# A change to a kernel

A Trainium2 kernel in Tile for eight cores. Each change is traced through the code before it is run; then its result is given, and at the end why.

## The inputs

From the reference program:

~~~python
D_MODEL = 1024
BATCH = 1
SEQ = 256
DEPTH = 2
GRID_W = 64
CTX_LEN = 256
N_MIXERS = 3
N_MOD = 6
EPS = 1e-6
S5_GROUP = 16
S5_GROUPS = D_MODEL // S5_GROUP
S5_STATE = 64
N_DIRS = 2
DT_MIN = 1e-3
DT_MAX = 1e-1
POOL_WINDOWS = (2, 4, 8, 16)
POOL_GROUPS = len(POOL_WINDOWS)
POOL_WIDTH = D_MODEL // POOL_GROUPS
FNET_GROUPS = 4
FNET_WIDTH = D_MODEL // FNET_GROUPS
D_FF = 2816
N_EXPERTS = 8
TOP_K = 2
D_FF_EXPERT = 3584
N_S5_LAYERS = (DEPTH - 1) // N_MIXERS + 1
N_POOL_LAYERS = (DEPTH - 2) // N_MIXERS + 1
N_FNET_LAYERS = (DEPTH - 3) // N_MIXERS + 1
N_DENSE_LAYERS = (DEPTH + 1) // 2
N_MOE_LAYERS = DEPTH // 2
kernel_name = "hybrid_s5_pool_fourier_moe_dit"
~~~

The reference program's inputs, by name, type and shape, before any split over the cores:

~~~text
x: bfloat16 [1, 256, 1024]
c: bfloat16 [1, 1024]
ctx: bfloat16 [1, 256, 1024]
c_ctx: bfloat16 [1024]
ada_w: bfloat16 [2, 1024, 6144]
ada_b: bfloat16 [2, 6144]
norm_mix: bfloat16 [2, 1024]
norm_ffn: bfloat16 [2, 1024]
norm_final: bfloat16 [1024]
s5_lambda_re: bfloat16 [1, 2, 64, 64]
s5_lambda_im: bfloat16 [1, 2, 64, 64]
s5_log_step: bfloat16 [1, 2, 64]
s5_b_re: bfloat16 [1, 2, 64, 64, 16]
s5_b_im: bfloat16 [1, 2, 64, 64, 16]
s5_c_re: bfloat16 [1, 2, 64, 16, 64]
s5_c_im: bfloat16 [1, 2, 64, 16, 64]
s5_d: bfloat16 [1, 1024]
s5_glu_w: bfloat16 [1, 1024, 1024]
s5_glu_b: bfloat16 [1, 1024]
pool_w: bfloat16 [1, 4, 256, 256]
pool_b: bfloat16 [1, 1024]
pool_scale: bfloat16 [1, 1024]
fnet_w: bfloat16 [0, 1024, 1024]
fnet_b: bfloat16 [0, 1024]
ffn_w_gate: bfloat16 [1, 1024, 2816]
ffn_w_up: bfloat16 [1, 1024, 2816]
ffn_w_down: bfloat16 [1, 2816, 1024]
moe_router: bfloat16 [1, 1024, 8]
moe_w_gate: bfloat16 [1, 8, 1024, 3584]
moe_w_up: bfloat16 [1, 8, 1024, 3584]
moe_w_down: bfloat16 [1, 8, 3584, 1024]
~~~

## The kernel

This version passes the check below. Parts that the changes do not touch are left out, as marked.

~~~python
import contextlib
import numpy as np
import ml_dtypes
import concourse.bass as bass
from concourse import mybir
DBG = None
BF = mybir.dt.bfloat16
F32 = mybir.dt.float32
ALU = mybir.AluOpType
ACTF = mybir.ActivationFunctionType
S3 = ("core_a", "core_b", "hbm")
EPS = 1e-6
def input_shard_spec():
    g = (None, None, S3)
    return {
        "s5_lambda_re": g + (None,),
        "s5_lambda_im": g + (None,),
        "s5_log_step": g,
        "s5_b_re": g + (None, None),
        "s5_b_im": g + (None, None),
        "s5_c_re": g + (None, None),
        "s5_c_im": g + (None, None),
# ... lines 23 to 32 left out
def _consts():
    kk = np.tile(np.concatenate([7.0 - np.arange(8), [1.0, 8.0, 0.5], 8.0 * np.arange(64)]), (128, 1))
    kk[64:, 0:8] = np.arange(8)
    f32 = kk.astype(np.float32)
    iota = np.tile(np.arange(256), (128, 1))
    ident = np.eye(128)
# ... lines 39 to 62 left out
def kernel(tc, ins, outs):
    nc = tc.nc
    V, A, PL, T, SP = nc.vector, nc.scalar, nc.gpsimd, nc.tensor, nc.sync
    out = outs[0]
    dep = mybir.DependencyInfo(mybir.DependencyClass.Sync, mybir.DependencyReason.DATA)
    def after(i, m):
        tc.add_manual_dep(i.ins, m.ins.name, dep, reason="pace")
        return i
    def dump(name, ap):
        if DBG is None:
            return
        t = nc.dram_tensor("dbg_" + name, list(ap.shape), ap.dtype, kind="Internal")
        DBG[name] = "dbg_" + name
        SP.dma_start(out=t[:] if len(ap.shape) == 1 else t[:], in_=ap)
    pid_sp = SP.partition_id()
# ... lines 78 to 82 left out
    m4_d = nc.inline_tensor(np.ascontiguousarray(np.tile(np.eye(32), (4, 4)).astype(np.float32)), name="cst_m4")
# ... lines 84 to 91 left out
    ):
        def psa(shape=(128, 512), dt=F32):
            return PSA.tile(list(shape), dt, name="pa", tag="pa")
        def psb(shape=(128, 1024), dt=F32):
            return PSB.tile(list(shape), dt, name="pb", tag="pb")
        cur = {"A": 57344, "B": 114688, "G": 43008, "W": 28672}
        def ralloc(reg, shape, dt, name):
            n = int(np.prod(shape[1:])) * (4 if dt == F32 else 2)
            t = R.tile(list(shape), dt, name=name, tag=name, offset=cur[reg])
            cur[reg] += (n + 31) // 32 * 32
            lim = {"A": 114688, "B": 172032, "G": 57344, "W": 43008}[reg]
            assert cur[reg] <= lim, (name, cur[reg])
            return t
        def ct(shape, dt, name, off):
            return C.tile(list(shape), dt, name=name, tag=name, offset=off)
        def pt(shape, dt, name):
            return P.tile(list(shape), dt, name=name, tag=name)
        RB0 = RBP.tile([128, 2048], BF, name="RB0")
        RB1 = RBP.tile([128, 2048], BF, name="RB1")
        adag = RBP.tile([128, 8, 18], F32, name="adag")
# ... lines 112 to 115 left out
        ident = cb[:, 0:128]
# ... lines 117 to 119 left out
        ones = cb[:, 896:1024]
        es = contextlib.ExitStack()
        cc = es.enter_context(tc.collective(replica_groups=[list(range(8))], shared_outs=[RB0[:], RB1[:], adag[:]], sems=8))
        def ag(dst, src, i, pat, rearr=False):
            kw = {"rearrange": pat} if rearr else {"repeat": pat}
            inc = cc.remote_dma_broadcast_einops(dst, src, remote_sem=cc.sems[i], **kw)
            return cc.wait_inc(cc.sems[i], inc, acquire=[dst])
        ccol = pt([128, 2, 8], BF, "ccol")
        lam = ralloc("G", [8, 2, 128], BF, "lam")
# ... lines 129 to 137 left out
        SP.dma_start(out=lst[:], in_=ins["s5_log_step"][0].rearrange("d g -> g d"))
        SP.dma_start(out=lam[:, 0, :].rearrange("g (d p) -> g d p", d=2), in_=ins["s5_lambda_re"][0].rearrange("d g p -> g d p"))
        SP.dma_start(out=lam[:, 1, :].rearrange("g (d p) -> g d p", d=2), in_=ins["s5_lambda_im"][0].rearrange("d g p -> g d p"))
        A.dma_start(out=cb[:, 0:128], in_=cb_d[:, 0:128])
        A.dma_start(out=cf[:], in_=cf_d[:])
        A.activation(dum2[:], mhalf[:], ACTF.Exp)
        X = ralloc("B", [128, 4, 1024], BF, "X")
        SP.dma_start(out=X[0:64], in_=ins["ctx"][0].rearrange("(p s) n -> p s n", s=4))
        SP.dma_start(out=ccol[:, 0, :], in_=ins["c_ctx"][:].rearrange("(p k) -> p k", k=8))
        SP.dma_start(out=ccol[:, 1, :], in_=ins["c"][0].rearrange("(p k) -> p k", k=8))
# ... lines 148 to 152 left out
        SP.dma_start(out=X[64:128], in_=ins["x"][0].rearrange("(p s) n -> p s n", s=4))
        wm = ralloc("A", [128, 8, 2, 128], BF, "wm")
        awv = [ins["ada_w"][l].rearrange("(p k) n -> p k n", k=8) for l in range(2)]
        SP.dma_start(out=wm[:, :, 0, :], in_=awv[0][:, :, bass.ds(pid_sp * 128, 128)])
        SP.dma_start(out=wm[:, :, 1, :], in_=awv[0][:, :, bass.ds(pid_sp * 128 + 1024, 128)])
        rowt = pt([1, 3, 128], BF, "rowt")
        SP.dma_start(out=rowt[:, 0, :], in_=ins["ada_b"][0:1, bass.ds(pid_sp * 128, 128)])
        SP.dma_start(out=rowt[:, 1, :], in_=ins["ada_b"][0:1, bass.ds(pid_sp * 128 + 1024, 128)])
        SP.dma_start(out=rowt[:, 2, :], in_=ins["norm_mix"][0:1, bass.ds(pid_sp * 128, 128)])
        SP.dma_start(out=cb[:, 128:1024], in_=cb_d[:, 128:1024])
        csh = ralloc("B", [128, 480], BF, "csh")
        SP.dma_start(out=csh[:], in_=cs_d[:])
        SP.dma_start(out=dcolb[:], in_=ins["s5_d"][0].rearrange("(p o) -> p o", o=1))
        awb = ralloc("A", [128, 2, 8, 768], BF, "awb")
        for l in (0,):
            for h in range(2):
                SP.dma_start(out=awb[:, l, :, 384 * h : 384 * h + 384], in_=awv[l][:, :, bass.ds(pid_sp * 768 + 384 * h, 384)])
        vr = ralloc("G", [53, 128], BF, "vr")
        for l in range(2):
            SP.dma_start(out=vr[41 + 6 * l : 47 + 6 * l], in_=ins["ada_b"][l, bass.ds(pid_sp * 768, 768)].rearrange("(t p) -> t p", p=128))
        SP.dma_start(out=vr[0:8], in_=ins["norm_mix"][1].rearrange("(k p) -> k p", p=128))
        SP.dma_start(out=vr[8:24], in_=ins["norm_ffn"][:].rearrange("l (k p) -> (l k) p", p=128))
        SP.dma_start(out=vr[24:32], in_=ins["pool_b"][0].rearrange("(k p) -> k p", p=128))
        SP.dma_start(out=vr[32:40], in_=ins["pool_scale"][0].rearrange("(k p) -> k p", p=128))
        SP.dma_start(out=vr[40:41], in_=ins["s5_glu_b"][:])
        for l in (1,):
            for h in range(2):
                SP.dma_start(out=awb[:, l, :, 384 * h : 384 * h + 384], in_=awv[l][:, :, bass.ds(pid_sp * 768 + 384 * h, 384)])
        gluw = ct([128, 8, 128], BF, "gluw", 5632)
        SP.dma_start(out=gluw[:], in_=ins["s5_glu_w"][0].rearrange("(k p) n -> p k n", p=128))
        wfg = ralloc("B", [128, 8, 352], BF, "wfg")
        wfu = ralloc("B", [128, 8, 352], BF, "wfu")
        wfd = ralloc("B", [128, 3, 1024], BF, "wfd")
        SP.dma_start(out=wfg[:], in_=ins["ffn_w_gate"][0].rearrange("(k p) n -> p k n", p=128))
        poolw = pt([128, 8, 256], BF, "poolw")
        r9f = pt([128, 8, 8], BF, "r9f")
# ... lines 189 to 191 left out
        wg, wu, wd = [None] * 4, [None] * 4, [None] * 4
        def load_gu(i, up, qs, m=None):
            wl, src, base, nm = (wu, usrc, 57344, "wu%d") if up else (wg, gsrc, 0, "wg%d")
            if wl[i] is None:
                wl[i] = R.tile([128, 8, 896], BF, name=nm % i, tag=nm % i, offset=base + 14336 * i)
            t = wl[i]
            for a_, b_ in qs:
                d_ = SP.dma_start(out=t[:, a_:b_], in_=src[:, a_:b_, 896 * i : 896 * i + 896])
                if m is not None:
                    after(d_, m)
        FULL = ((0, 4), (4, 8))
        def load_d(p):
            t = R.tile([128, 28, 256], BF, name="wd%d" % p, tag="wd%d" % p, offset=114688 + 14336 * p)
            for a_ in (0, 14):
                SP.dma_start(out=t[:, a_ : a_ + 14], in_=dsrc[:, a_ : a_ + 14, 256 * p : 256 * p + 256])
            wd[p] = t
        onef = ct([128, 128], F32, "onef", 17408)
        V.memset(onef[:], 1.0)
        def rsq(dst, src, n, shape):
            V.tensor_scalar(dst, src, 1.0 / n, EPS, ALU.mult, ALU.add)
            PL.tensor_tensor(dst, dst, mhalf[:].to_broadcast(shape), ALU.pow)
        def warm(n):
            wt_ = psa()
            for _ in range(n):
                T.matmul(wt_[:], ident, cb[:, 0:512], start=True, stop=True)
        ms = contextlib.ExitStack()
        ms.enter_context(tc.manual_schedule(engines={mybir.EngineType.PE, mybir.EngineType.Activation, mybir.EngineType.DVE, mybir.EngineType.SP}))
# ... lines 219 to 233 left out
        _n = [0]
        def small():
            _n[0] += 1
            return sm[:, _n[0] - 1, :]
# ... lines 238 to 242 left out
        E = ralloc("G", [128, 8, 10], F32, "E")
# ... lines 244 to 246 left out
        A.activation(th, a_, ACTF.Tanh, scale=0.5)
        sct = pt([128, 2, 8], F32, "sct")
        A.activation(sct[:], ccol[:], ACTF.Tanh, scale=0.5)
        MG = 12582912.0
        TPI = 6.283185
# ... lines 252 to 254 left out
        prs = ralloc("G", [128, 2, 8, 11], F32, "prs")
        def phase(E_, ph_, pr_, k0, k1):
            n = k1 - k0
            E_.tensor_tensor(ph_[:, 0], yb.unsqueeze(2).to_broadcast([128, 8, n]), kk[:, k0:k1].unsqueeze(1).to_broadcast([128, 8, n]), ALU.mult)
            E_.tensor_scalar(ph_[:, 1], ph_[:, 0], 0.25, None, ALU.add)
            E_.tensor_scalar(pr_[:], ph_[:], MG, -MG, ALU.add, ALU.add)
            E_.tensor_tensor(ph_[:], ph_[:], pr_[:], ALU.subtract)
# ... lines 262 to 264 left out
        scb = pt([128, 8], BF, "scb")
# ... lines 266 to 277 left out
        PW = ralloc("G", [128, 2, 8, 9], F32, "PW")
# ... lines 279 to 312 left out
        Bp = ralloc("A", [128, 2, 8, 8, 16], BF, "Bp")
        def bx(t):
            return t.unsqueeze(2).to_broadcast([128, 8, 8, 16])
        rot = ct([128, 2, 8, 64], BF, "rot", 0)
# ... lines 317 to 321 left out
        ss0 = pt([128, 4], F32, "ss0")
        xo = ralloc("B", [128, 4, 128], BF, "xo")
        V.tensor_copy(xo[:], X[:, :, bass.ds(pid_v * 128, 128)])
        for s in range(3):
            A.activation(sqs[:, s % 2, :], X[:, s, :], ACTF.Square, accum_out=ss0[:, s : s + 1])
        for i in range(2):
            V.tensor_tensor(m1[:], Px[:, 0], bx(Bb[:, i]), ALU.mult)
            V.tensor_tensor(m2[:], Px[:, 1], bx(Bb[:, 1 - i]), ALU.mult)
            V.tensor_tensor(Bp[:, i], m1[:], m2[:], ALU.subtract if i == 0 else ALU.add)
            if i == 0:
                sqv = ralloc("B", [128, 1024], BF, "sqv")
                V.scalar_tensor_tensor(sqv[:], X[:, 3, :], 1.0, X[:, 3, :], ALU.mult, ALU.mult, accum_out=ss0[:, 3:4])
        inv0 = pt([128, 4], F32, "inv0")
        rsq(inv0[:], ss0[:], 1024, [128, 4])
        A.activation(rot[:].rearrange("p a g k -> p (a g k)"), ph[:].rearrange("p a g k -> p (a g k)"), ACTF.Sin, scale=TPI)
        rs_, rc_ = rot[:, 0], rot[:, 1]
        Asc = ct([128, 8, 64], F32, "Asc", 2048)
# ... lines 339 to 350 left out
        CY = ralloc("B", [128, 2, 8, 8, 16], BF, "CY")
# ... lines 352 to 354 left out
        pn2 = ralloc("A", [128, 8, 8, 16], BF, "pn2")
        def cy(E_, n1, n2, i):
            E_.tensor_tensor(n1[:], Px[:, 0, :, rev], bx(C1[:, i]), ALU.mult)
            E_.tensor_tensor(n2[:], Px[:, 1, :, rev], bx(C1[:, 1 - i]), ALU.mult)
            E_.tensor_tensor(CY[:, i], n1[:], n2[:], ALU.add if i == 0 else ALU.subtract)
        cy(PL, pn1, pn2, 1)
        pm = psa((128, 384))
# ... lines 362 to 370 left out
        for q in range(2):
            pb = psb((128, 4, 2, 128), BF)
            for g in range(4):
                for i in range(2):
                    T.transpose(pb[:, g, i, :], Bp[:, i, 4 * q + g].rearrange("p k h -> p (k h)"), ident)
            A.activation(BpT[:, 4 * q : 4 * q + 4].rearrange("p g i c -> p (g i c)"), pb[:].rearrange("p g i c -> p (g i c)"), ACTF.Copy)
        u = ralloc("G", [128, 8, 4, 16], BF, "u")
        for s in range(4):
            V.scalar_tensor_tensor(u[:, :, s, :], xo[:, s, :].rearrange("p (g h) -> p g h", g=8), inv0[:, s : s + 1], modc[:, 1].rearrange("p (g h) -> p g h", g=8), ALU.mult, ALU.mult)
        V.tensor_tensor(u[:], u[:], modc[:, 2].rearrange("p (g h) -> p g h", g=8).unsqueeze(2).to_broadcast([128, 8, 4, 16]), ALU.add)
        U = ct([128, 8, 64], BF, "U", 4096)
# ... lines 382 to 392 left out
        G = ralloc("A", [128, 2, 8, 64], BF, "G")
        H = ralloc("W", [128, 2, 8, 32], BF, "H")
        ysb = [ralloc("W", [32, 8, 4, 16], BF, "ysb%d" % q) for q in range(2)]
        cy(V, n1, n2, 0)
        for i in range(2):
# ... lines 398 to 422 left out
        pv = psa((128, 53), BF)
        T.transpose(pv[:], vr[:], ident[0:53, 0:53])
        vc = pt([128, 53], F32, "vc")
        V.tensor_copy(vc[:], pv[:])
        pa_ = psa((128, 12))
        for l in range(2):
            for t in range(6):
                for k in range(8):
                    T.matmul(pa_[:, 6 * l + t : 6 * l + t + 1], awb[:, l, k, 128 * t : 128 * t + 128], scb[:, k : k + 1], start=(k == 0), stop=(k == 7))
        adao = pt([128, 12], F32, "adao")
        adi = V.tensor_tensor(adao[:], pa_[:], vc[:, 41:53], ALU.add)
        ag(adag[:, :, 0:12], adao[:], 0, "R p f -> S p R f")
        after(SP.dma_start(out=wfu[:], in_=ins["ffn_w_up"][0].rearrange("(k p) n -> p k n", p=128)), adi)
        after(SP.dma_start(out=wfd[:, 0:2], in_=ins["ffn_w_down"][0, 0:256].rearrange("(k p) n -> p k n", p=128)), adi)
        after(SP.dma_start(out=wfd[0:96, 2], in_=ins["ffn_w_down"][0, 256:352]), adi)
# ... lines 438 to 444 left out
        for i in range(2):
# ... lines 446 to 455 left out
        warm(4)
# ... lines 457 to 469 left out
        zi = A.activation(z[:], pz[:].rearrange("p t c -> p c t"), ACTF.Gelu_apprx_tanh)
        zall = RB0[:].rearrange("p (r t) -> p r t", r=8)
        ag(zall, z[:].rearrange("p c t -> p (c t)"), 1, "R p f -> S p R f")
        after(SP.dma_start(out=poolw[:], in_=ins["pool_w"][0].rearrange("g (k p) n -> p (g k) n", p=128)), zi)
        after(SP.dma_start(out=r9f[:], in_=ins["moe_router"][0].rearrange("(k p) e -> p k e", p=128)), zi)
        after(SP.dma_start(out=cb[:, 1024:1280], in_=cb_d[:, 1024:1280]), zi)
        load_gu(0, False, ((0, 2),), zi)
        xT = ct([128, 64, 4], F32, "xT", 7680)
        px = psa((128, 4, 64), BF)
        for s in range(4):
            T.transpose(px[:, s, :], xo[64:128, s, :], ident[64:128, 64:128])
        V.tensor_copy(xT[:], px[:].rearrange("p s c -> p c s"))
        ada = pt([128, 2, 48], F32, "ada")
        for l in range(2):
            V.tensor_copy(ada[:, l].rearrange("p (r t) -> p r t", r=8), adag[:, :, 6 * l : 6 * l + 6])
        wcols = pt([128, 3, 8], F32, "wcols")
# ... lines 486 to 494 left out
        FT = [(0, 128), (128, 128), (256, 96)]
        def fold(E_, wt, k):
            if E_ is A:
                A.activation(wt[:, k], wt[:, k], ACTF.Copy, scale=wcols[:, 0, k : k + 1])
            else:
                V.tensor_scalar(wt[:, k], wt[:, k], wcols[:, 0, k : k + 1], None, ALU.mult)
# ... lines 501 to 507 left out
        for k in range(3):
            fold(V, wfg, k)
        for k in range(1):
            fold(A, wfu, k)
        warm(2)
        pg = psa((128, 256))
# ... lines 514 to 520 left out
        hi_ = V.scalar_tensor_tensor(h1b[:], gq[:], gm0h[:], xT[:].rearrange("p c s -> p (c s)"), ALU.mult, ALU.add)
        hall = RB1[:].rearrange("p (r t) -> p r t", r=8)
        ag(hall, h1b[:], 2, "R p f -> S p R f")
        load_gu(0, False, ((2, 5), (5, 8)), hi_)
        load_gu(1, False, FULL, hi_)
        A.activation(dum2[:], gt[:, 0:1], ACTF.Silu)
        for f, (o, n) in enumerate(FT):
            V.tensor_copy(bcol[0:n, f::3], pbias[0:n, f::3])
        for k in range(3, 8):
            fold(V, wfg, k)
        for k in range(1, 5):
            fold(A, wfu, k)
        for k in range(5, 8):
            fold(V, wfu, k)
        gp = pt([128, 2, 8], F32, "gp")
        V.tensor_tensor(gp[:, 0], ada[:, 1, 16:24], vc[:, 32:40], ALU.mult)
        V.tensor_tensor(gp[:, 1], gp[:, 0], vc[:, 24:32], ALU.mult)
        gpb = pt([128, 2, 8], BF, "gpb")
        V.tensor_copy(gpb[:], gp[:])
# ... lines 540 to 543 left out
        gbr = ralloc("B", [128, 1024], BF, "gbr")
# ... lines 545 to 552 left out
        INV = ct([128, 256], F32, "INV", 14848)
# ... lines 554 to 559 left out
        p2s = []
        def gu(f, i, p2):
            o, n = FT[f]
            for k in range(8):
                T.matmul(p2[0:n, i, :], (wfg, wfu)[i][:, k, o : o + n], hall[:, k, :], start=(k == 0), stop=(k == 7))
# ... lines 565 to 567 left out
        for tt in range(2):
# ... lines 569 to 574 left out
        for tt in range(2):
# ... lines 576 to 580 left out
        for tt in range(2):
# ... lines 582 to 588 left out
        for f, p2 in enumerate((p0, p1, pt2)):
            n = FT[f][1]
            g_ = C.tile([128, 2, 256], BF, name="gu_%d" % f, tag="gu_%d" % f, offset=(5632, 6656, 18944)[f])
# ... lines 592 to 598 left out
        pds = [psa((128, 2, 256)) for _ in range(4)]
        def down(m, f):
            o, n = FT[f]
            T.matmul(pds[m // 2][:, m % 2], wfd[0:n, f, m * 128 : m * 128 + 128], act[0:n, f], start=(f == 0), stop=(f == 2))
# ... lines 603 to 615 left out
        load_gu(2, False, ((0, 4),), fi_)
# ... lines 617 to 626 left out
        pr2 = psb((128, 1024))
# ... lines 628 to 633 left out
        warm(4)
# ... lines 635 to 641 left out
        for tt in range(2):
# ... lines 643 to 648 left out
        h2i = V.tensor_copy(h2o[:], ph2[:])
        h2 = RB1[:].rearrange("p (t c) -> p t c", t=2)
        ag(RB1[:].rearrange("p (t r c) -> p t r c", t=2, r=8), h2o[:], 4, "R p t f -> S p t R f")
        load_gu(2, False, ((4, 6),), h2i)
        xb = pt([128, 18], F32, "xb")
        jk = ct([128, 2, 128], BF, "jk", 6656)
        for tt in range(2):
# ... lines 656 to 662 left out
        for tt in range(2):
            T.matmul(plp[:, 8 * tt : 8 * tt + 8], h2T[:, 128 * tt : 128 * tt + 128], R9o[:], start=True, stop=True)
        xbi = V.tensor_copy(xb[:, 2:18], plp[:])
        ag(adag[:], xb[:], 7, "R p f -> S p R f")
        load_gu(2, False, ((6, 8),), xbi)
# ... lines 668 to 675 left out
        for k in range(8):
            g = k // 2
            V.scalar_tensor_tensor(poolw[:, k], poolw[:, k], wcols[:, 1, k : k + 1], pr2[:, 256 * g : 256 * g + 256], ALU.mult, ALU.mult)
# ... lines 679 to 687 left out
        warm(4)
# ... lines 689 to 692 left out
        ssl = pt([128, 18], F32, "ssl")
# ... lines 694 to 696 left out
        hb = ct([128, 2, 1024], BF, "hb", 10752)
        V.tensor_tensor(hb[:, 0], h2[:, 0], gbr[:], ALU.add)
        pmw = ct([128, 2, 4, 128], BF, "pmw", 0)
        for tt in range(2):
            V.tensor_scalar(pmw[:, tt], poolm, iv2[:, tt : tt + 1], None, ALU.mult)
        plt_ = ct([128, 8, 256], BF, "plt", 4096)
        pmx = [psb((128, 1024)) for _ in range(2)]
        for q in range(4):
            pp = psa((128, 2, 256))
# ... lines 706 to 712 left out
            if q == 1:
                V.tensor_tensor(hb[:, 1], h2[:, 1], gbr[:], ALU.add)
        PR9 = pt([128, 2, 8, 8], BF, "PR9")
        V.tensor_copy(PR9[:, 0], ppr[:])
        V.tensor_tensor(PR9[:, 1], ppr[:], PR9[:, 0], ALU.subtract)
        lgc = pt([128, 2, 8], F32, "lgc")
        V.tensor_tensor(lgc[:], ssl[:, 2:18].rearrange("p (t e) -> p t e", t=2), rb[:, 8:16].unsqueeze(1).to_broadcast([128, 2, 8]), ALU.add)
        h3 = ct([128, 2, 1024], BF, "h3", 15872)
        for tt in range(2):
            for g in range(4):
                cs = slice(256 * g, 256 * g + 256)
                for kq in range(2):
                    T.matmul(pmx[tt][:, cs], plt_[:, 2 * g + kq, 128 * tt : 128 * tt + 128], poolw[:, 2 * g + kq, :], start=(kq == 0), stop=False)
                T.matmul(pmx[tt][:, cs], ident, hb[:, tt, cs], start=False, stop=True)
        pl9 = [psa((128, 8)) for _ in range(2)]
        for tt in range(2):
            n = 0
            for k in range(8):
                for v in range(2):
                    T.matmul(pl9[tt][:], plt_[:, k, 128 * tt : 128 * tt + 128], PR9[:, v, k], start=(n == 0), stop=(n == 15))
                    n += 1
        ss3 = pt([128, 2], F32, "ss3")
        scr3 = ct([128, 1024], BF, "scr3", 0)
        for tt in range(2):
            V.tensor_copy(h3[:, tt], pmx[tt][:])
            A.activation(scr3[:], pmx[tt][:], ACTF.Square, accum_out=ss3[:, tt : tt + 1])
            V.tensor_tensor(lgc[:, tt], pl9[tt][:], lgc[:, tt], ALU.add)
        iv3 = pt([128, 2], F32, "iv3")
        rsq(iv3[:], ss3[:], 1024, [128, 2])
        lg = pt([128, 2, 9], F32, "lg")
        for tt in range(2):
# ... lines 744 to 747 left out
        for tt in range(2):
# ... lines 749 to 753 left out
        ppos = psa((128, 4))
# ... lines 755 to 759 left out
        Pi = ct([128, 2, 256], BF, "Pi", 6144)
# ... lines 761 to 766 left out
        for tt in range(2):
# ... lines 768 to 773 left out
        for tt in range(2):
            V.tensor_scalar(Pw[:, tt], iota, rt[:, 4, tt : tt + 1], rt[:, 2, tt : tt + 1], ALU.is_equal, ALU.mult)
        pgs = [psa((128, 2, 256)) for _ in range(4)]
        xs = ct([128, 8, 256], BF, "xs", 0)
        for q in range(4):
# ... lines 779 to 782 left out
            for j in range(2):
                k = 2 * q + j
                if j == 0:
# ... lines 786 to 793 left out
        def dmm(o, l, r_, **kw):
            i_ = T.matmul(o.shape_from_register(sr1), l, r_.shape_from_register(sr1), **kw)
            tc.add_manual_dep(i_.ins, mv1.ins.name, ndep, reason="shape")
            return i_
        for p in range(4):
            load_d(p)
        pwt = poolw[:, 0:2]
        ppw = psb((128, 2, 256), BF)
        for sl_ in range(2):
# ... lines 803 to 809 left out
        am = ct([128, 28, 256], BF, "am", 4096)
# ... lines 811 to 822 left out
        nf4 = R.tile([128, 256], BF, name="nf4", tag="nf4", offset=57344)
        for q in range(4):
            SP.dma_start(out=nf4[32 * q : 32 * q + 32], in_=ins["norm_final"][256 * q : 256 * q + 256].partition_broadcast(32))
        m4 = R.tile([128, 128], F32, name="m4", tag="m4", offset=57856)
        SP.dma_start(out=m4[:], in_=m4_d[:])
        mo = R.tile([128, 8, 2, 4, 32], BF, name="mo", tag="mo", offset=0)
        yT = R.tile([128, 4, 2, 256], BF, name="yT", tag="yT", offset=4096)
        yb_ = R.tile([128, 4, 2, 2, 128], BF, name="yb", tag="yb", offset=8192)
        def fin_a(q):
            for j in range(2):
                m = 2 * q + j
                if j == 0:
                    V.tensor_scalar(yT[:, q, j], pgs[q][:, j], ada[:, 1, 40 + m : 41 + m], None, ALU.mult)
                else:
                    A.activation(yT[:, q, j], pgs[q][:, j], ACTF.Copy, scale=ada[:, 1, 40 + m : 41 + m])
            tp = psb((128, 2, 2, 128), BF)
            for j in range(2):
                for sl_ in range(2):
                    T.transpose(tp[:, j, sl_], yT[:, q, j, 128 * sl_ : 128 * sl_ + 128], ident)
            V.tensor_copy(yb_[:, q], tp[:])
        def fin_b(q):
            po = psb((128, 2, 256))
            for j in range(2):
                for sl_ in range(2):
                    T.matmul(po[:, j], yb_[:, q, j, sl_], pwt[:, sl_], start=(sl_ == 0), stop=(sl_ == 1))
            ov = mo[:, :, :, q, :].rearrange("p s h f -> p h s f")
            iv_ = po[:].rearrange("p h (s f) -> p h s f", s=8)
            V.tensor_copy(ov[:, 0], iv_[:, 0])
            A.activation(ov[:, 1], iv_[:, 1], ACTF.Copy)
        for q in range(4):
            for j in range(2):
                for f in range(28):
                    dmm(pgs[q][:, j], wd[q][:, f, 128 * j : 128 * j + 128], am[:, f], start=(f == 0), stop=(f == 27))
# ... lines 856 to 863 left out
        ph4 = [psa((128, 128)) for _ in range(2)]
        for h in range(2):
            T.matmul(ph4[h][:], ident, h3o[:, 128 * h : 128 * h + 128], start=True, stop=False)
        warm(4)
# ... lines 868 to 870 left out
        scr4 = R.tile([128, 256], BF, name="scr4", tag="scr4", offset=58368)
        h4o = R.tile([128, 256], BF, name="h4o", tag="h4o", offset=58880)
        ss4 = pt([128, 2], F32, "ss4")
        for h in range(2):
            A.activation(scr4[:, 128 * h : 128 * h + 128], ph4[h][:], ACTF.Square, accum_out=ss4[:, h : h + 1])
        psf = psa((128, 2))
        T.matmul(psf[:], m4[:], ss4[:], start=True, stop=True)
        st4 = pt([128, 2], F32, "st4")
        V.tensor_copy(st4[:], psf[:])
        iv4 = pt([128, 1], F32, "iv4")
        V.tensor_tensor(iv4[:], st4[:, 0:1], st4[:, 1:2], ALU.add)
        rsq(iv4[:], iv4[:], 1024, [128, 1])
# ... lines 883 to 892 left out
~~~

## The check

Each version is built for the chip and then run in the instruction-level simulator with its race detector on. The run must end, and the outputs must be finite and agree with the reference within bounds. A version can fail by a data race, a semaphore race, a deadlock, NaN or inf, wrong values, a read of memory that it has not written, or a refusal by the build. The simulator fills memory that was never written with NaN and refuses most reads of bytes that still belong to an earlier tile. Tile gives a tile its slot at its first write; tiles of one tag take their slots in the order in which the code first writes them, while other ready work may be reordered; a deadlock over slots is found when the kernel is built.

## Change 1, to the kernel above

~~~diff
--- before.py
+++ after.py
@@ -119,7 +119,7 @@
         tri = cb[:, 768:896]
         ones = cb[:, 896:1024]
         es = contextlib.ExitStack()
-        cc = es.enter_context(tc.collective(replica_groups=[list(range(8))], shared_outs=[RB0[:], RB1[:], adag[:]], sems=8))
+        cc = es.enter_context(tc.collective(replica_groups=[list(range(8))], shared_outs=[RB0[:], RB1[:], adag[:]], sems=9))
         def ag(dst, src, i, pat, rearr=False):
             kw = {"rearrange": pat} if rearr else {"repeat": pat}
             inc = cc.remote_dma_broadcast_einops(dst, src, remote_sem=cc.sems[i], **kw)
@@ -164,26 +164,29 @@
         SP.dma_start(out=csh[:], in_=cs_d[:])
         SP.dma_start(out=dcolb[:], in_=ins["s5_d"][0].rearrange("(p o) -> p o", o=1))
         awb = ralloc("A", [128, 2, 8, 768], BF, "awb")
-        for l in (0,):
-            for h in range(2):
-                SP.dma_start(out=awb[:, l, :, 384 * h : 384 * h + 384], in_=awv[l][:, :, bass.ds(pid_sp * 768 + 384 * h, 384)])
         vr = ralloc("G", [53, 128], BF, "vr")
-        for l in range(2):
+        def lawb(l, h):
+            SP.dma_start(out=awb[:, l, :, 384 * h : 384 * h + 384], in_=awv[l][:, :, bass.ds(pid_sp * 768 + 384 * h, 384)])
+        def lvb(l):
             SP.dma_start(out=vr[41 + 6 * l : 47 + 6 * l], in_=ins["ada_b"][l, bass.ds(pid_sp * 768, 768)].rearrange("(t p) -> t p", p=128))
+        lawb(0, 0)
+        lvb(0)
+        lvb(1)
         SP.dma_start(out=vr[0:8], in_=ins["norm_mix"][1].rearrange("(k p) -> k p", p=128))
+        lawb(0, 1)
         SP.dma_start(out=vr[8:24], in_=ins["norm_ffn"][:].rearrange("l (k p) -> (l k) p", p=128))
         SP.dma_start(out=vr[24:32], in_=ins["pool_b"][0].rearrange("(k p) -> k p", p=128))
+        lawb(1, 0)
         SP.dma_start(out=vr[32:40], in_=ins["pool_scale"][0].rearrange("(k p) -> k p", p=128))
         SP.dma_start(out=vr[40:41], in_=ins["s5_glu_b"][:])
-        for l in (1,):
-            for h in range(2):
-                SP.dma_start(out=awb[:, l, :, 384 * h : 384 * h + 384], in_=awv[l][:, :, bass.ds(pid_sp * 768 + 384 * h, 384)])
+        lawb(1, 1)
         gluw = ct([128, 8, 128], BF, "gluw", 5632)
         SP.dma_start(out=gluw[:], in_=ins["s5_glu_w"][0].rearrange("(k p) n -> p k n", p=128))
         wfg = ralloc("B", [128, 8, 352], BF, "wfg")
         wfu = ralloc("B", [128, 8, 352], BF, "wfu")
         wfd = ralloc("B", [128, 3, 1024], BF, "wfd")
         SP.dma_start(out=wfg[:], in_=ins["ffn_w_gate"][0].rearrange("(k p) n -> p k n", p=128))
+        SP.dma_start(out=wfu[:], in_=ins["ffn_w_up"][0].rearrange("(k p) n -> p k n", p=128))
         poolw = pt([128, 8, 256], BF, "poolw")
         r9f = pt([128, 8, 8], BF, "r9f")
         gsrc = ins["moe_w_gate"][0, 0].rearrange("(k p) n -> p k n", p=128)
@@ -322,17 +325,12 @@
         ss0 = pt([128, 4], F32, "ss0")
         xo = ralloc("B", [128, 4, 128], BF, "xo")
         V.tensor_copy(xo[:], X[:, :, bass.ds(pid_v * 128, 128)])
-        for s in range(3):
+        for s in range(4):
             A.activation(sqs[:, s % 2, :], X[:, s, :], ACTF.Square, accum_out=ss0[:, s : s + 1])
         for i in range(2):
             V.tensor_tensor(m1[:], Px[:, 0], bx(Bb[:, i]), ALU.mult)
             V.tensor_tensor(m2[:], Px[:, 1], bx(Bb[:, 1 - i]), ALU.mult)
             V.tensor_tensor(Bp[:, i], m1[:], m2[:], ALU.subtract if i == 0 else ALU.add)
-            if i == 0:
-                sqv = ralloc("B", [128, 1024], BF, "sqv")
-                V.scalar_tensor_tensor(sqv[:], X[:, 3, :], 1.0, X[:, 3, :], ALU.mult, ALU.mult, accum_out=ss0[:, 3:4])
-        inv0 = pt([128, 4], F32, "inv0")
-        rsq(inv0[:], ss0[:], 1024, [128, 4])
         A.activation(rot[:].rearrange("p a g k -> p (a g k)"), ph[:].rearrange("p a g k -> p (a g k)"), ACTF.Sin, scale=TPI)
         rs_, rc_ = rot[:, 0], rot[:, 1]
         Asc = ct([128, 8, 64], F32, "Asc", 2048)
@@ -357,6 +355,8 @@
             E_.tensor_tensor(n1[:], Px[:, 0, :, rev], bx(C1[:, i]), ALU.mult)
             E_.tensor_tensor(n2[:], Px[:, 1, :, rev], bx(C1[:, 1 - i]), ALU.mult)
             E_.tensor_tensor(CY[:, i], n1[:], n2[:], ALU.add if i == 0 else ALU.subtract)
+        inv0 = pt([128, 4], F32, "inv0")
+        rsq(inv0[:], ss0[:], 1024, [128, 4])
         cy(PL, pn1, pn2, 1)
         pm = psa((128, 384))
         for k in range(8):
@@ -374,6 +374,20 @@
                 for i in range(2):
                     T.transpose(pb[:, g, i, :], Bp[:, i, 4 * q + g].rearrange("p k h -> p (k h)"), ident)
             A.activation(BpT[:, 4 * q : 4 * q + 4].rearrange("p g i c -> p (g i c)"), pb[:].rearrange("p g i c -> p (g i c)"), ACTF.Copy)
+        pv = psa((128, 53), BF)
+        T.transpose(pv[:], vr[:], ident[0:53, 0:53])
+        vc = pt([128, 53], F32, "vc")
+        adao = pt([128, 12], F32, "adao")
+        def ada_mm(l):
+            pa_ = psa((128, 6))
+            for t in range(6):
+                for k in range(8):
+                    T.matmul(pa_[:, t : t + 1], awb[:, l, k, 128 * t : 128 * t + 128], scb[:, k : k + 1], start=(k == 0), stop=(k == 7))
+            return pa_
+        def ada_ag(l, pa_):
+            i_ = V.tensor_tensor(adao[:, 6 * l : 6 * l + 6], pa_[:], vc[:, 41 + 6 * l : 47 + 6 * l], ALU.add)
+            ag(adag[:, :, 6 * l : 6 * l + 6], adao[:, 6 * l : 6 * l + 6], 8 * l, "R p f -> S p R f")
+            return i_
         u = ralloc("G", [128, 8, 4, 16], BF, "u")
         for s in range(4):
             V.scalar_tensor_tensor(u[:, :, s, :], xo[:, s, :].rearrange("p (g h) -> p g h", g=8), inv0[:, s : s + 1], modc[:, 1].rearrange("p (g h) -> p g h", g=8), ALU.mult, ALU.mult)
@@ -394,6 +408,7 @@
         H = ralloc("W", [128, 2, 8, 32], BF, "H")
         ysb = [ralloc("W", [32, 8, 4, 16], BF, "ysb%d" % q) for q in range(2)]
         cy(V, n1, n2, 0)
+        pa0 = ada_mm(0)
         for i in range(2):
             pS = psa((128, 8, 64))
             for g in range(8):
@@ -420,21 +435,8 @@
         for h in range(2):
             A.activation(Tg[:, :, 4 * h : 4 * h + 4, :], pT[:, 4 * h : 4 * h + 4].rearrange("p t (g h) -> p g t h", g=8), ACTF.Copy)
         A.activation(dum2[:], rot[:, 0, 0, 0:1], ACTF.Gelu_apprx_tanh)
-        pv = psa((128, 53), BF)
-        T.transpose(pv[:], vr[:], ident[0:53, 0:53])
-        vc = pt([128, 53], F32, "vc")
-        V.tensor_copy(vc[:], pv[:])
-        pa_ = psa((128, 12))
-        for l in range(2):
-            for t in range(6):
-                for k in range(8):
-                    T.matmul(pa_[:, 6 * l + t : 6 * l + t + 1], awb[:, l, k, 128 * t : 128 * t + 128], scb[:, k : k + 1], start=(k == 0), stop=(k == 7))
-        adao = pt([128, 12], F32, "adao")
-        adi = V.tensor_tensor(adao[:], pa_[:], vc[:, 41:53], ALU.add)
-        ag(adag[:, :, 0:12], adao[:], 0, "R p f -> S p R f")
-        after(SP.dma_start(out=wfu[:], in_=ins["ffn_w_up"][0].rearrange("(k p) n -> p k n", p=128)), adi)
-        after(SP.dma_start(out=wfd[:, 0:2], in_=ins["ffn_w_down"][0, 0:256].rearrange("(k p) n -> p k n", p=128)), adi)
-        after(SP.dma_start(out=wfd[0:96, 2], in_=ins["ffn_w_down"][0, 256:352]), adi)
+        pa1 = ada_mm(1)
+        warm(3)
         rsf, rcf = rs_.rearrange("p g c -> p (g c)"), rc_.rearrange("p g c -> p (g c)")
         V.tensor_tensor(tm[:, 0], Ssb[:, 0], rcf, ALU.mult)
         V.tensor_tensor(tm[:, 3], Ssb[:, 0], rsf, ALU.mult)
@@ -442,6 +444,8 @@
         V.tensor_tensor(tm[:, 2], Ssb[:, 1], rcf, ALU.mult)
         V.tensor_tensor(w[:, 0], tm[:, 0], tm[:, 1], ALU.add)
         V.tensor_tensor(w[:, 1], tm[:, 2], tm[:, 3], ALU.subtract)
+        V.tensor_copy(vc[:], pv[:])
+        ada_ag(0, pa0)
         for i in range(2):
             V.tensor_tensor_scan(G[:, i].rearrange("p g c -> p (g c)"), Asc[:].rearrange("p g c -> p (g c)"), w[:, i], 0.0, ALU.mult, ALU.add)
         tm2 = tm[:].rearrange("p a (g c) -> p a g c", g=8)[:, :, :, 0:32]
@@ -453,7 +457,7 @@
         V.tensor_tensor(H[64:128, 0, :, ::-1], tm2[64:128, 0], tm2[64:128, 1], ALU.subtract)
         V.tensor_tensor(H[0:64, 1], tm2[0:64, 2], tm2[0:64, 3], ALU.add)
         V.tensor_tensor(H[64:128, 1, :, ::-1], tm2[64:128, 2], tm2[64:128, 3], ALU.add)
-        warm(4)
+        ada_ag(1, pa1)
         pYs = [psa((32, 4, 128)) for _ in range(2)]
         for g in range(8):
             o = pYs[g // 4][:, g % 4, :]
@@ -470,10 +474,11 @@
         zi = A.activation(z[:], pz[:].rearrange("p t c -> p c t"), ACTF.Gelu_apprx_tanh)
         zall = RB0[:].rearrange("p (r t) -> p r t", r=8)
         ag(zall, z[:].rearrange("p c t -> p (c t)"), 1, "R p f -> S p R f")
+        after(SP.dma_start(out=wfd[:, 0:2], in_=ins["ffn_w_down"][0, 0:256].rearrange("(k p) n -> p k n", p=128)), zi)
+        after(SP.dma_start(out=wfd[0:96, 2], in_=ins["ffn_w_down"][0, 256:352]), zi)
         after(SP.dma_start(out=poolw[:], in_=ins["pool_w"][0].rearrange("g (k p) n -> p (g k) n", p=128)), zi)
         after(SP.dma_start(out=r9f[:], in_=ins["moe_router"][0].rearrange("(k p) e -> p k e", p=128)), zi)
         after(SP.dma_start(out=cb[:, 1024:1280], in_=cb_d[:, 1024:1280]), zi)
-        load_gu(0, False, ((0, 2),), zi)
         xT = ct([128, 64, 4], F32, "xT", 7680)
         px = psa((128, 4, 64), BF)
         for s in range(4):
@@ -505,11 +510,15 @@
             for f, (o, n) in enumerate(FT):
                 for k in range(8):
                     T.matmul(pbias[0:n, 3 * i + f : 3 * i + f + 1], wt[:, k, o : o + n], shb[:, 0, k : k + 1], start=(k == 0), stop=(k == 7))
+        gp = pt([128, 2, 8], F32, "gp")
+        V.tensor_tensor(gp[:, 0], ada[:, 1, 16:24], vc[:, 32:40], ALU.mult)
+        V.tensor_tensor(gp[:, 1], gp[:, 0], vc[:, 24:32], ALU.mult)
+        gpb = pt([128, 2, 8], BF, "gpb")
+        V.tensor_copy(gpb[:], gp[:])
+        for k in range(8):
+            fold(V, wfg, k)
         for k in range(3):
-            fold(V, wfg, k)
-        for k in range(1):
             fold(A, wfu, k)
-        warm(2)
         pg = psa((128, 256))
         for k in range(8):
             T.matmul(pg[:], gluw[:, k, :], zall[:, k, :], start=(k == 0), stop=(k == 7))
@@ -521,22 +530,16 @@
         hi_ = V.scalar_tensor_tensor(h1b[:], gq[:], gm0h[:], xT[:].rearrange("p c s -> p (c s)"), ALU.mult, ALU.add)
         hall = RB1[:].rearrange("p (r t) -> p r t", r=8)
         ag(hall, h1b[:], 2, "R p f -> S p R f")
-        load_gu(0, False, ((2, 5), (5, 8)), hi_)
+        load_gu(0, False, FULL, hi_)
         load_gu(1, False, FULL, hi_)
+        load_gu(2, False, ((0, 2),), hi_)
         A.activation(dum2[:], gt[:, 0:1], ACTF.Silu)
         for f, (o, n) in enumerate(FT):
             V.tensor_copy(bcol[0:n, f::3], pbias[0:n, f::3])
-        for k in range(3, 8):
-            fold(V, wfg, k)
-        for k in range(1, 5):
+        for k in range(6, 8):
             fold(A, wfu, k)
-        for k in range(5, 8):
+        for k in range(3, 6):
             fold(V, wfu, k)
-        gp = pt([128, 2, 8], F32, "gp")
-        V.tensor_tensor(gp[:, 0], ada[:, 1, 16:24], vc[:, 32:40], ALU.mult)
-        V.tensor_tensor(gp[:, 1], gp[:, 0], vc[:, 24:32], ALU.mult)
-        gpb = pt([128, 2, 8], BF, "gpb")
-        V.tensor_copy(gpb[:], gp[:])
         R9 = ralloc("B", [128, 8, 8], BF, "R9")
         R9o = ralloc("B", [128, 8], BF, "R9o")
         prow = psb((1, 1024))
@@ -613,7 +616,7 @@
                 fi_ = A.activation(ffo[:, 2 * m : 2 * m + 2], pds[m][:], ACTF.Copy)
         par = RB0[:].rearrange("p (r t) -> p r t", r=8)
         ag(par, ffo[:], 3, "R p S f -> S p R f", rearr=True)
-        load_gu(2, False, ((0, 4),), fi_)
+        load_gu(2, False, ((2, 4),), fi_)
         dg0 = pt([128, 128], BF, "dg0")
         V.tensor_scalar(dg0[:], ident, own[:, 0, 5:6], None, ALU.mult)
         V.scalar_tensor_tensor(h1[:], gq[:], gm0h[:], xT[:].rearrange("p c s -> p (c s)"), ALU.mult, ALU.add)
@@ -631,7 +634,7 @@
         for h in range(2):
             T.matmul(pr3[:, 512 * h : 512 * h + 512], ones[0:1, :], gprow[:, 1, 512 * h : 512 * h + 512], start=True, stop=True)
         A.activation(gbr[:], pr3[:], ACTF.Copy)
-        warm(4)
+        warm(2)
         prb = psa((1, 16))
         for k in range(8):
             T.matmul(prb[:, 0:8], shb[:, 1, k : k + 1], r9f[:, k, :], start=(k == 0), stop=(k == 7))
@@ -639,6 +642,11 @@
             T.matmul(prb[:, 8:16], gpb[:, 1, k : k + 1], R9[:, k, :], start=(k == 0), stop=(k == 7))
         rbr = pt([1, 16], F32, "rbr")
         V.tensor_copy(rbr[:], prb[:])
+        def pfold(k):
+            g = k // 2
+            V.scalar_tensor_tensor(poolw[:, k], poolw[:, k], wcols[:, 1, k : k + 1], pr2[:, 256 * g : 256 * g + 256], ALU.mult, ALU.mult)
+        for k in range(4):
+            pfold(k)
         for tt in range(2):
             ts_ = slice(128 * tt, 128 * tt + 128)
             T.matmul(ph2[:, tt], h1b[:, ts_], ident, start=True, stop=False)
@@ -649,7 +657,6 @@
         h2i = V.tensor_copy(h2o[:], ph2[:])
         h2 = RB1[:].rearrange("p (t c) -> p t c", t=2)
         ag(RB1[:].rearrange("p (t r c) -> p t r c", t=2, r=8), h2o[:], 4, "R p t f -> S p t R f")
-        load_gu(2, False, ((4, 6),), h2i)
         xb = pt([128, 18], F32, "xb")
         jk = ct([128, 2, 128], BF, "jk", 6656)
         for tt in range(2):
@@ -664,7 +671,7 @@
             T.matmul(plp[:, 8 * tt : 8 * tt + 8], h2T[:, 128 * tt : 128 * tt + 128], R9o[:], start=True, stop=True)
         xbi = V.tensor_copy(xb[:, 2:18], plp[:])
         ag(adag[:], xb[:], 7, "R p f -> S p R f")
-        load_gu(2, False, ((6, 8),), xbi)
+        load_gu(2, False, ((4, 8),), xbi)
         for i in range(3):
             load_gu(i, True, FULL, xbi)
         load_gu(3, False, FULL)
@@ -673,9 +680,8 @@
         T.matmul(prb2[:], onef[0:1, :], rbr[:], start=True, stop=True)
         rb = pt([128, 16], F32, "rb")
         V.tensor_copy(rb[:], prb2[:])
-        for k in range(8):
-            g = k // 2
-            V.scalar_tensor_tensor(poolw[:, k], poolw[:, k], wcols[:, 1, k : k + 1], pr2[:, 256 * g : 256 * g + 256], ALU.mult, ALU.mult)
+        for k in range(4, 8):
+            pfold(k)
         pwT = ralloc("B", [128, 16, 128], BF, "pwT")
         ppr = psa((128, 8, 8))
         for q in range(2):
@@ -685,24 +691,24 @@
                 g, oc, ic = m // 4, (m // 2) % 2, m % 2
                 T.transpose(pb[:, j], poolw[:, 2 * g + ic, 128 * oc : 128 * oc + 128], ident)
             A.activation(pwT[:, 8 * q : 8 * q + 8], pb[:], ACTF.Copy)
-        warm(4)
+        warm(1)
         for k in range(8):
             g, ic = k // 2, k % 2
             for oc in range(2):
                 T.matmul(ppr[:, k], pwT[:, 4 * g + 2 * oc + ic], R9[:, 2 * g + oc, :], start=(oc == 0), stop=(oc == 1))
+        hb = ct([128, 2, 1024], BF, "hb", 10752)
+        V.tensor_tensor(hb[:, 0], h2[:, 0], gbr[:], ALU.add)
         ssl = pt([128, 18], F32, "ssl")
         V.tensor_reduce(ssl[:], adag[:].rearrange("p r f -> p f r"), mybir.AxisListType.X, ALU.add)
         iv2 = pt([128, 2], F32, "iv2")
         rsq(iv2[:], ssl[:, 0:2], 1024, [128, 2])
-        hb = ct([128, 2, 1024], BF, "hb", 10752)
-        V.tensor_tensor(hb[:, 0], h2[:, 0], gbr[:], ALU.add)
+        V.tensor_tensor(hb[:, 1], h2[:, 1], gbr[:], ALU.add)
         pmw = ct([128, 2, 4, 128], BF, "pmw", 0)
         for tt in range(2):
             V.tensor_scalar(pmw[:, tt], poolm, iv2[:, tt : tt + 1], None, ALU.mult)
         plt_ = ct([128, 8, 256], BF, "plt", 4096)
-        pmx = [psb((128, 1024)) for _ in range(2)]
         for q in range(4):
-            pp = psa((128, 2, 256))
+            pp = psb((128, 2, 256))
             for j in range(2):
                 for tt in range(2):
                     T.matmul(pp[:, j, 128 * tt : 128 * tt + 128], h2[:, tt, 256 * q + 128 * j : 256 * q + 128 * j + 128], pmw[:, tt, q], start=True, stop=True)
@@ -710,35 +716,46 @@
                 A.activation(plt_[:, 2 * q : 2 * q + 2], pp[:], ACTF.Copy)
             else:
                 V.tensor_copy(plt_[:, 2 * q : 2 * q + 2], pp[:])
-            if q == 1:
-                V.tensor_tensor(hb[:, 1], h2[:, 1], gbr[:], ALU.add)
         PR9 = pt([128, 2, 8, 8], BF, "PR9")
         V.tensor_copy(PR9[:, 0], ppr[:])
         V.tensor_tensor(PR9[:, 1], ppr[:], PR9[:, 0], ALU.subtract)
         lgc = pt([128, 2, 8], F32, "lgc")
         V.tensor_tensor(lgc[:], ssl[:, 2:18].rearrange("p (t e) -> p t e", t=2), rb[:, 8:16].unsqueeze(1).to_broadcast([128, 2, 8]), ALU.add)
         h3 = ct([128, 2, 1024], BF, "h3", 15872)
-        for tt in range(2):
-            for g in range(4):
-                cs = slice(256 * g, 256 * g + 256)
-                for kq in range(2):
-                    T.matmul(pmx[tt][:, cs], plt_[:, 2 * g + kq, 128 * tt : 128 * tt + 128], poolw[:, 2 * g + kq, :], start=(kq == 0), stop=False)
-                T.matmul(pmx[tt][:, cs], ident, hb[:, tt, cs], start=False, stop=True)
-        pl9 = [psa((128, 8)) for _ in range(2)]
+        ss3 = pt([128, 2, 2], F32, "ss3")
+        scr3 = ct([128, 1024], BF, "scr3", 0)
+        scr5 = ct([128, 1024], BF, "scr5", 2048)
+        pmx = [[psa() for _ in range(2)] for _ in range(2)]
+        for tt in range(2):
+            for hh in range(2):
+                pm_ = pmx[tt][hh]
+                for gg in range(2):
+                    g = 2 * hh + gg
+                    cs = slice(256 * g, 256 * g + 256)
+                    o = pm_[:, 256 * gg : 256 * gg + 256]
+                    for kq in range(2):
+                        T.matmul(o, plt_[:, 2 * g + kq, 128 * tt : 128 * tt + 128], poolw[:, 2 * g + kq, :], start=(kq == 0), stop=False)
+                    T.matmul(o, ident, hb[:, tt, cs], start=False, stop=True)
+        pl9 = psb((128, 2, 8))
         for tt in range(2):
             n = 0
             for k in range(8):
                 for v in range(2):
-                    T.matmul(pl9[tt][:], plt_[:, k, 128 * tt : 128 * tt + 128], PR9[:, v, k], start=(n == 0), stop=(n == 15))
+                    T.matmul(pl9[:, tt], plt_[:, k, 128 * tt : 128 * tt + 128], PR9[:, v, k], start=(n == 0), stop=(n == 15))
                     n += 1
-        ss3 = pt([128, 2], F32, "ss3")
-        scr3 = ct([128, 1024], BF, "scr3", 0)
-        for tt in range(2):
-            V.tensor_copy(h3[:, tt], pmx[tt][:])
-            A.activation(scr3[:], pmx[tt][:], ACTF.Square, accum_out=ss3[:, tt : tt + 1])
-            V.tensor_tensor(lgc[:, tt], pl9[tt][:], lgc[:, tt], ALU.add)
+        warm(6)
+        V.tensor_copy(h3[:, 0, 0:512], pmx[0][0][:])
+        A.activation(scr3[:, 0:512], pmx[0][1][:], ACTF.Square, accum_out=ss3[:, 0, 1:2])
+        V.tensor_copy(h3[:, 0, 512:1024], pmx[0][1][:])
+        A.activation(scr3[:, 512:1024], pmx[0][0][:], ACTF.Square, accum_out=ss3[:, 0, 0:1])
+        V.tensor_copy(h3[:, 1, 0:512], pmx[1][0][:])
+        A.activation(scr5[:, 0:512], pmx[1][1][:], ACTF.Square, accum_out=ss3[:, 1, 1:2])
+        V.tensor_copy(h3[:, 1, 512:1024], pmx[1][1][:])
+        A.activation(scr5[:, 512:1024], pmx[1][0][:], ACTF.Square, accum_out=ss3[:, 1, 0:1])
+        V.tensor_tensor(lgc[:], pl9[:], lgc[:], ALU.add)
         iv3 = pt([128, 2], F32, "iv3")
-        rsq(iv3[:], ss3[:], 1024, [128, 2])
+        V.tensor_tensor(iv3[:], ss3[:, :, 0], ss3[:, :, 1], ALU.add)
+        rsq(iv3[:], iv3[:], 1024, [128, 2])
         lg = pt([128, 2, 9], F32, "lg")
         for tt in range(2):
             V.scalar_tensor_tensor(lg[:, tt, 0:8], lgc[:, tt], iv3[:, tt : tt + 1], rb[:, 0:8], ALU.mult, ALU.add)
@@ -751,12 +768,13 @@
         le = lg[:, :, 8]
         V.tensor_tensor(selb[:], le, mx[:, :, 1], ALU.is_ge)
         V.tensor_tensor(rt[:, 3], selb[:], iv3[:], ALU.mult)
-        ppos = psa((128, 4))
+        ppos = psb((128, 4))
         T.matmul(ppos[:, 0:1], tri, selb[:, 0:1], start=True, stop=True)
         T.matmul(ppos[:, 1:2], tri, selb[:, 1:2], start=True, stop=False)
         T.matmul(ppos[:, 1:2], ones, selb[:, 0:1], start=False, stop=True)
         T.matmul(ppos[:, 2:3], ones, selb[:, 0:1], start=True, stop=False)
         T.matmul(ppos[:, 2:3], ones, selb[:, 1:2], start=False, stop=True)
+        warm(2)
         Pi = ct([128, 2, 256], BF, "Pi", 6144)
         Pw = ct([128, 2, 256], BF, "Pw", 7168)
         V.tensor_copy(rt[:, 4], ppos[:, 0:2])
@@ -782,7 +800,7 @@
                     T.matmul(pgs[q][:, j], h3[:, tt, 128 * k : 128 * k + 128], Pi[:, tt], start=(tt == 0), stop=(tt == 1))
             for j in range(2):
                 k = 2 * q + j
-                if j == 0:
+                if q % 2 == 0:
                     V.tensor_scalar(xs[:, k], pgs[q][:, j], wcols[:, 2, k : k + 1], ada[:, 1, 24 + k : 25 + k], ALU.mult, ALU.add)
                 else:
                     A.activation(xs[:, k], pgs[q][:, j], ACTF.Identity, scale=wcols[:, 2, k : k + 1], bias=ada[:, 1, 24 + k : 25 + k])
@@ -828,31 +846,30 @@
         mo = R.tile([128, 8, 2, 4, 32], BF, name="mo", tag="mo", offset=0)
         yT = R.tile([128, 4, 2, 256], BF, name="yT", tag="yT", offset=4096)
         yb_ = R.tile([128, 4, 2, 2, 128], BF, name="yb", tag="yb", offset=8192)
+        pds_ = lambda q, j: pgs[2 * (q % 2) + j][:, 0]
         def fin_a(q):
-            for j in range(2):
-                m = 2 * q + j
-                if j == 0:
-                    V.tensor_scalar(yT[:, q, j], pgs[q][:, j], ada[:, 1, 40 + m : 41 + m], None, ALU.mult)
-                else:
-                    A.activation(yT[:, q, j], pgs[q][:, j], ACTF.Copy, scale=ada[:, 1, 40 + m : 41 + m])
+            V.tensor_scalar(yT[:, q, 0], pds_(q, 0), ada[:, 1, 40 + 2 * q : 41 + 2 * q], None, ALU.mult)
+            A.activation(yT[:, q, 1], pds_(q, 1), ACTF.Copy, scale=ada[:, 1, 41 + 2 * q : 42 + 2 * q])
             tp = psb((128, 2, 2, 128), BF)
             for j in range(2):
                 for sl_ in range(2):
                     T.transpose(tp[:, j, sl_], yT[:, q, j, 128 * sl_ : 128 * sl_ + 128], ident)
             V.tensor_copy(yb_[:, q], tp[:])
         def fin_b(q):
-            po = psb((128, 2, 256))
+            ov = mo[:, :, :, q, :].rearrange("p s h f -> p h s f")
             for j in range(2):
+                po = psb((128, 256))
                 for sl_ in range(2):
-                    T.matmul(po[:, j], yb_[:, q, j, sl_], pwt[:, sl_], start=(sl_ == 0), stop=(sl_ == 1))
-            ov = mo[:, :, :, q, :].rearrange("p s h f -> p h s f")
-            iv_ = po[:].rearrange("p h (s f) -> p h s f", s=8)
-            V.tensor_copy(ov[:, 0], iv_[:, 0])
-            A.activation(ov[:, 1], iv_[:, 1], ACTF.Copy)
+                    T.matmul(po[:], yb_[:, q, j, sl_], pwt[:, sl_], start=(sl_ == 0), stop=(sl_ == 1))
+                iv_ = po[:].rearrange("p (s f) -> p s f", s=8)
+                if j == 0:
+                    V.tensor_copy(ov[:, 0], iv_)
+                else:
+                    A.activation(ov[:, 1], iv_, ACTF.Copy)
         for q in range(4):
             for j in range(2):
                 for f in range(28):
-                    dmm(pgs[q][:, j], wd[q][:, f, 128 * j : 128 * j + 128], am[:, f], start=(f == 0), stop=(f == 27))
+                    dmm(pds_(q, j), wd[q][:, f, 128 * j : 128 * j + 128], am[:, f], start=(f == 0), stop=(f == 27))
                 if j == 0 and q > 0:
                     fin_a(q - 1)
             if q > 0:
@@ -864,22 +881,20 @@
         ph4 = [psa((128, 128)) for _ in range(2)]
         for h in range(2):
             T.matmul(ph4[h][:], ident, h3o[:, 128 * h : 128 * h + 128], start=True, stop=False)
-        warm(4)
+        warm(3)
         for h in range(2):
             for r in range(8):
                 T.matmul(ph4[h][:], mp[:, r, h, :], ident, start=False, stop=(r == 7))
         scr4 = R.tile([128, 256], BF, name="scr4", tag="scr4", offset=58368)
         h4o = R.tile([128, 256], BF, name="h4o", tag="h4o", offset=58880)
         ss4 = pt([128, 2], F32, "ss4")
+        A.activation(scr4[:, 0:128], ph4[0][:], ACTF.Square, accum_out=ss4[:, 0:1])
+        V.scalar_tensor_tensor(scr4[:, 128:256], ph4[1][:], 1.0, ph4[1][:], ALU.mult, ALU.mult, accum_out=ss4[:, 1:2])
+        psf = psa((128, 1))
         for h in range(2):
-            A.activation(scr4[:, 128 * h : 128 * h + 128], ph4[h][:], ACTF.Square, accum_out=ss4[:, h : h + 1])
-        psf = psa((128, 2))
-        T.matmul(psf[:], m4[:], ss4[:], start=True, stop=True)
-        st4 = pt([128, 2], F32, "st4")
-        V.tensor_copy(st4[:], psf[:])
+            T.matmul(psf[:], m4[:], ss4[:, h : h + 1], start=(h == 0), stop=(h == 1))
         iv4 = pt([128, 1], F32, "iv4")
-        V.tensor_tensor(iv4[:], st4[:, 0:1], st4[:, 1:2], ALU.add)
-        rsq(iv4[:], iv4[:], 1024, [128, 1])
+        rsq(iv4[:], psf[:], 1024, [128, 1])
         for h in range(2):
             hs = slice(128 * h, 128 * h + 128)
             V.scalar_tensor_tensor(h4o[:, hs], ph4[h][:], iv4[:], nf4[:, hs], ALU.mult, ALU.mult)
~~~

### Trace

1. The hunks in order.
 - `sems=8` becomes 9.
 - The SP loads of `awb`, `vr` and `wfu` are reordered.
 - The Square of X row 3 moves from DVE to ACT, and `sqv` goes.
 - `inv0` moves later.
 - `pv`, `ada_mm` and `ada_ag` split the ada product into two psa tiles and two gathers (semaphores 0 and 8).
 - The `wfd` loads now follow `zi`.
 - The `gp` block and the folds are rearranged.
 - The pieces of `wg0` and `wg2` are moved.
 - `pfold` is split 4+4, and warm counts change.
 - `hb` is written earlier; `pp` moves to psb; `pmx` becomes four psa tiles; `pl9` and `ppos` move to psb; `scr5` is new.
 - `xs` work is divided by q.
 - `pds_` changes the expert output banks, and `fin_b` uses two psb tiles per q.
 - The final sum of squares puts half on DVE, accumulates `psf` on PE, and drops `st4`.

2. Semaphores. `ag(..., 8 * l, ...)` uses indices 0 and 8, and `sems=9` covers 8. Visible other indices are 1, 2, 3, 4 and 7, so no increment is shared with 8. The payloads are `adao[:, 0:6]` and `adao[:, 6:12]`, landing in `adag[:, :, 0:6]` and `[:, :, 6:12]`, which are disjoint. `ada` is copied from both before `h1b`; the gather into `adag[:]` on semaphore 7 comes after gathers that depend on those results from every core. That keeps a peer from overwriting `adag` early.

3. Does `pv` read an unwritten row of `vr`? Rows 0:8, 8:24, 24:32, 32:40, 40, 41:47 and 47:53 are all loaded by SP lines above it. `vc` is written by `V.tensor_copy(vc[:], pv[:])` directly before `ada_ag(0, pa0)`, the first reader. Each `awb` half is written by `lawb(l, h)` once: (0,0), (0,1), (1,0), (1,1), so 768 columns per l. Closed.

4. psa slots around the scan. Four live `pds` tiles show at least four slots. `pv` and `pa0` stay live while two `pS` tiles are made; `pa1` and `warm(3)` follow and need slots freed by the evacuation of earlier tiles. The readers of `pv` and `pa0` on DVE are written behind `w` in the manual schedule, and `w` comes from `Ssb`, not from a later PE write in the printed lines. `ada_ag(1, pa1)` precedes the `pYs` use. Lines 398 to 422 are left out, so any further psa tile there is not counted. No cycle is visible. Each `pa_` column is a complete group of eight matmuls before the next start clears the bank's bits, so no partial sum is lost.

5. `ss0`. ACT runs s=0..3 into `sqs[:, 0], [1], [0], [1]`, with `ss0[:, s:s+1]` covering all four columns; `inv0` is computed after them and read first in `u`. Removing `sqv` only lowers later region B offsets by 2048 bytes.

6. Folds. `wfg` takes k=0..7 on DVE. `wfu` takes 0,1,2 and 6,7 on ACT and 3,4,5 on DVE: every k once. `pbias` reads the weights before both, and Tile tracks that order. `gp` reads `ada` and `vc`, both written earlier.

7. Weight pieces. `wg0` and `wg1` load FULL at `hi_`; `wg2` loads (0,2), (2,4), (4,8), all of 8. `wg2` starts at 28672, the bytes of region W, so its write waits on W tiles such as `H` and `ysb`, last used before `z`. Could a W tile be first written after `hi_`? None is printed; some allocations are left out, so this remains unseen.

8. The pool section. `pp` for q=0..3 rotates through psb, evacuated each time. `pr2` is released after `pfold(7)`, ahead of it. The four `pmx` tiles need `ppr`'s slot, and the `PR9` lines release it without needing `pmx`. `warm(6)` needs a fifth psa tile: it waits for the first `pmx` tile to be released; `pmx[0][0]`, for one, is read by the first V copy and the second ACT Square, and neither needs the warm matmuls. `pl9` sits in psb, and its readers come after its matmuls. Each `pmx` tile holds two 256-column groups, finished one after the other.

9. `scr5` spans 2048..4096 and `scr3` 0..2048; `pmw` spans 0..2048 and `plt` starts at 4096, so `scr5` meets neither, and `xs` at 0..4096 waits for both. `hb` at 10752..14848 ends where `INV` begins. `ss3` has all four cells written: [0,1], [0,0], [1,1], [1,0]. `lgc` takes one PSUM input, `pl9`, plus SBUF.

10. `pds_`. Pairs go q=0: pgs[0],[1]; q=1: [2],[3]; q=2: [0],[1]; q=3: [2],[3]. `fin_a(0)` is emitted after q=1 j=0, before q=2 writes; `fin_a(1)` during q=2 before q=3. All `[:, 0]` areas were written over 256 columns by the gather, so reads beyond a register-set width find earlier data. `fin_b` shapes are `[128, 8, 32]` on both sides.

11. The end: `V.scalar_tensor_tensor(scr4[:, 128:256], ph4[1][:], 1.0, ph4[1][:], ALU.mult, ALU.mult, accum_out=ss4[:, 1:2])`. Is each operand legal? `ph4 = [psa((128, 128)) ...]` is PSUM, so both tensor inputs come from PSUM. The Trainium skill's PSUM page allows a VectorE instruction at most one tensor input from PSUM; given two, trn2 reads the second as zeros and reports no error. The exceptions are pointer scalars and the match-value pairs, and this is neither. The removed `sqv` form had both inputs in SBUF, and the removed ending squared PSUM on ACT with one input. The printed lines contain no copy of `ph4[1]` to SBUF.

12. Consequence if it were executed as the chip does: `ss4[:, 1]` would be 0, `psf` would miss half the squares, and `iv4` would be too large by about the square root of two, affecting every output. If the operand rule is enforced at construction, the kernel is not built at all. The rest of the tail is legal: `psf` accumulates two matmuls, and `rsq(iv4[:], psf[:], ...)` reads PSUM only on DVE, with Pool touching `iv4`, not `psf`.

13. Weighing. The only certain break of a hardware rule is step 11's two PSUM inputs, met on every schedule. Being an illegal operand pair, it would first be met as a refusal when the instruction is built; wrong values are the next likeliest form, and a pass remains possible if neither builder nor simulator enforces the rule. Steps 4 and 7 leave smaller doubts in unseen lines. The forecast is a refusal by the build.

Verdict before the run: the build refuses it (chance of passing: 27 in 100).

### Result

The version was refused by the build.

~~~text
AssertionError: scalar_tensor_tensor: in0 and in1 cannot both be in PSUM; an instruction reads at most one non-scalar input from PSUM (copy one to SBUF first)
~~~

## Trying a fix

Step 11 found it. `in0` and `in1` of the message are both `ph4[1][:]`, a `psa` tile, in the call that fills `scr4[:, 128:256]`. One needs an SBUF copy; `h4o[:, 128:256]` is free until its final write. No other printed VectorE line pairs two PSUM tensors.

~~~diff
--- before.py
+++ after.py
@@ -890,5 +890,6 @@
         ss4 = pt([128, 2], F32, "ss4")
         A.activation(scr4[:, 0:128], ph4[0][:], ACTF.Square, accum_out=ss4[:, 0:1])
-        V.scalar_tensor_tensor(scr4[:, 128:256], ph4[1][:], 1.0, ph4[1][:], ALU.mult, ALU.mult, accum_out=ss4[:, 1:2])
+        V.tensor_copy(h4o[:, 128:256], ph4[1][:])
+        V.scalar_tensor_tensor(scr4[:, 128:256], ph4[1][:], 1.0, h4o[:, 128:256], ALU.mult, ALU.mult, accum_out=ss4[:, 1:2])
         psf = psa((128, 1))
         for h in range(2):
~~~

The square now has one PSUM and one SBUF input and still runs on DVE. The copy rounds one factor to bf16, which barely moves a sum over 1024 values, and the last loop rewrites `h4o` only after `iv4`. No new tile or byte is needed. What remains is a fault that the refusal hid: slot order around the left-out scan lines, the earlier `wg2` load over region W, or a race in the split gather. Chance of passing: 77 in 100.

The patched version passed the check.

The run confirms that one SBUF input satisfies the builder and that the rest of the change passes the check; the patched version was not run on a chip. The patch cures the fault and keeps half of the squares on DVE. It gives up the fp32 value of one factor, now rounded to bf16, and adds a DVE copy ahead of the square.

## Why change 1 failed

The rule that decides the case is the limit of one non-scalar PSUM input to a VectorE instruction, which the Trainium skill's PSUM page states and the build asserts when the instruction is made. Before the change, the ending squared with `A.activation(..., ACTF.Square, accum_out=ss4[:, h : h + 1])`, which takes one tensor input, so the rule was never in play there.

On a chip. The build refuses this version, so no program exists and nothing reaches a chip.

The trace in hindsight. The forecast was right, and by the right cause: step 11 decided it. Step 4 rested partly on left-out lines and step 7 on left-out allocations. The patched version keeps the `pv`, `pa0` and `pa1` tiles and the `wg2` pieces, so its run settles those doubts for the check. Step 13 left open whether the builder enforces the rule; the message shows that it does. Step 12's account of the smaller sum was not run.

To carry over. When a square with `accum_out` is moved from `A.activation` to `V.scalar_tensor_tensor`, check where the squared tile lives: it becomes both tensor inputs, and at most one may come from PSUM.
